# A change to a kernel

A Trainium2 kernel in raw Bass. Each change is traced through the code before it is run; then its result is given, and at the end why.

## The inputs

From the reference program:

~~~python
D_MODEL = 1024
BATCH = 1
SEQ = 512
DEPTH = 2
CTX_LEN = 256
GRID_W = 64
BLOCK = 128
WINDOW = 128
ROPE_BASE = 10000.0
EPS = 1e-6
N_MOD = 6
D_FF = 4 * D_MODEL
A_HEADS = 4
A_HEAD_DIM = D_MODEL // 8
A_WIDTH = A_HEADS * A_HEAD_DIM
A_GATES = 4 * A_HEADS
B_HEADS = 8
B_KV_HEADS = 2
B_HEAD_DIM = D_MODEL // 16
B_WIDTH = B_HEADS * B_HEAD_DIM
B_KV_WIDTH = B_KV_HEADS * B_HEAD_DIM
AB_IN = 4 * A_WIDTH + A_GATES + B_WIDTH + 2 * B_KV_WIDTH
AB_OUT = A_WIDTH + B_WIDTH
C_HEADS = 8
C_KV_HEADS = 2
C_HEAD_DIM = D_MODEL // 8
C_WIDTH = C_HEADS * C_HEAD_DIM
C_KV_WIDTH = C_KV_HEADS * C_HEAD_DIM
C_IN = C_WIDTH + 2 * C_KV_WIDTH
D_MIX = D_MODEL
HEAD_DIM = 64
A_WIDTH_2 = A_HEADS * HEAD_DIM
A_CHUNK = 128
B_DK = 64
B_DV = 64
B_WIDTH_2 = B_HEADS * B_DV
B_CONV = 4
B_CHUNK = 64
C_HEADS_2 = 4
C_DK = 32
C_DV = 64
C_KEY = C_HEADS_2 * C_DK
C_WIDTH_2 = C_HEADS_2 * C_DV
C_RANK = 16
C_TAU = 16.0
C_CHUNK = 64
D_FF_2 = 2816
ALPHA = (2.0 * DEPTH) ** 0.25
EPS_2 = 1e-5
def setup_inputs(seed=0):
    out = dict(first_inputs(seed))
    for name, value in second_inputs(seed + 1).items():
        if name != "x":
            out[name + "_2"] = value
    return out
def setup_inputs(seed=0):
    import zlib
    import numpy as np
    out = dict(_drawn_inputs(seed))
    spreads = {}
    factors = {'norm1_g': 3.129,
     'mlstm_norm_g': 8.0,
     'swa_q_norm_g': 8.0,
     'swa_k_norm_g': 8.0,
     'swa_sink': 8.0,
     'c_q_norm_g': 8.0,
     'c_k_norm_g': 8.0,
     'sgu_ln_g_2': 8.0,
     'sgu_ln_b_2': 57.543,
     'sgu_b_2': 3.502,
     'gdn_norm_g_2': 2.838,
     'gla_gate_b_2': 8.0,
     'gla_norm_g_2': 5.131}
    for name, (base, spread) in spreads.items():
        noise = np.random.default_rng([zlib.crc32(name.encode()), seed]).standard_normal(out[name].shape)
        drawn = base * np.exp(spread * noise) if base else spread * noise
        out[name] = __import__('jax').numpy.asarray(drawn.astype(out[name].dtype))
    for name, factor in factors.items():
        out[name] = (out[name] * factor).astype(out[name].dtype)
    return out
~~~

## The kernel

This version passes the check below. Parts that the changes do not touch are left out, as marked.

~~~python
from contextlib import ExitStack
import numpy as np
import concourse.bass as bass
from concourse import mybir
F32 = mybir.dt.float32
F32R = mybir.dt.float32r
ALU = mybir.AluOpType
ACT = mybir.ActivationFunctionType
AX = mybir.AxisListType.X
P = 128
D = 1024
KD = D // P
CTX = 256
SEQ = 512
TOK = CTX + SEQ
NT = TOK // P
NCT = CTX // P
NLT = SEQ // P
# ... lines 19 to 23 left out
ALL = [(0, 384), (384, 768)]
LAT = [(256, 768)]
# ... lines 26 to 45 left out
    at, out = 0, {}
    for name, cols in names:
# ... lines 48 to 63 left out
    for name, base, heads in (("self", 0, 4), ("selb", 32, 4)):
# ... lines 65 to 84 left out
def ftiles(w, cols, kt=KD):
# ... lines 86 to 100 left out
def ttiles(w, cols, kt=KD):
# ... lines 102 to 105 left out
MIX_ORDER = [0, 1, 6, 7, 2, 3, 4, 5]
# ... lines 107 to 138 left out
        self.sem = sem
        self.seen = {}
    def at(self, who, k):
        return self.seen.get(who, 0) + k + 1
    def advance(self, who, n):
        self.seen[who] = self.seen.get(who, 0) + n
    def next(self, who, step=1):
        self.seen[who] = self.seen.get(who, 0) + step
        return self.seen[who]
class Out:
    def __init__(self, bank, ready, who, freed, reuse):
        self.bank, self.ready, self.who, self.freed, self.reuse = bank, ready, who, freed, reuse
class Banks:
    def __init__(self):
        self.n, self.done, self.user = 0, {"act": 0, "dve": 0}, [None] * 8
        self.first = 0
    def take(self, who):
        bank = self.first + self.n % (8 - self.first)
# ... lines 157 to 161 left out
def program(nc, xT_d, vec_d, shared_d, first_d, second_d, gup_d, sguw_d, sgub_d, crow_d, ada_d, w_d, out_d):
    with ExitStack() as ctx:
        def sb(name, cols):
            return ctx.enter_context(nc.sbuf_tensor(name, [P, cols], F32))
        def signal(name):
            return Signal(ctx.enter_context(nc.semaphore(name)))
# ... lines 168 to 171 left out
        XH = ctx.enter_context(nc.sbuf_tensor("XH", [P, 2 * KD, TOK], F32))
        X, H = XH[:, 0:KD, :], XH[:, KD:2 * KD, :]
        H_r = nc.alloc_sbuf_tensor_at("H_r", [P, KD, TOK], F32R, offset=nc.sbuf_base - KD * TOK * 4)
        ring, ring_lo = with_rounded("ring", [P, RING, SLAB, P])
        ring_hi = ctx.enter_context(nc.sbuf_tensor("ring_hi", [P, RING, SLAB, P], F32R))
        ARENA = 24608
        arena, arena_r = with_rounded("arena", [P, ARENA])
# ... lines 179 to 181 left out
        mods = ctx.enter_context(nc.sbuf_tensor("mods", [P, 2, 2, 48], F32))
        amul = ctx.enter_context(nc.sbuf_tensor("amul", [P, 2, 2, 2, 8], F32))
        cs = ctx.enter_context(nc.sbuf_tensor("cs", [P, 8, 2], F32))
        small = sb("small", 160)
        PS = ctx.enter_context(nc.psum_tensor("PS", [P, 8, 512], F32))
        def V(name, i=0, n=1):
            return vec[:, VOFF[name][0] + i:VOFF[name][0] + i + n]
        def C(name, i=0, n=P):
            if name in SHARED_AT:
                return con[:, SHARED_AT[name] + i:SHARED_AT[name] + i + n]
            at = FIRST_AT[name] if name in FIRST_AT else SECOND_AT[name]
            return con2[:, at + i:at + i + n]
        def area(at, *dims, of=arena):
            n = int(np.prod(dims))
            assert at + n <= ARENA, (at, n)
            a = of[:, at:at + n]
            if len(dims) == 2:
                return a.rearrange("p (a b) -> p a b", a=dims[0])
            if len(dims) == 3:
                return a.rearrange("p (a b c) -> p a b c", a=dims[0], b=dims[1])
            return a
# ... lines 203 to 232 left out
        def a_link(act, ins):
            ins.then_inc(act_step.sem, 1)
            act.wait_ge(act_step.sem, act_step.next("act"))
        def v_link(dve, ins):
            ins.then_inc(dve_step.sem, 1)
            dve.wait_ge(dve_step.sem, dve_step.next("dve"))
# ... lines 239 to 495 left out
        def planned(kt, n=1):
            Planned.at += SLAB * kt // (SLAB // n)
            return (Planned.at - 1) // SLAB
        def ftile(rhs, segs, who, ev, kt=KD, post=None, late=None):
# ... lines 500 to 519 left out
        def split_input(dve, src, second, k, lo, hi):
            x, x_hi = src[:, k, lo:hi], xhi(second, k, lo, hi)
            high_part(x_hi, x).then_inc(xhi_ready.sem, 1)
            dve.wait_ge(xhi_ready.sem, xhi_ready.next("dve"))
            nc.vector.tensor_tensor(H_r[:, k, lo:hi], x, x_hi.bitcast(F32), ALU.subtract).then_inc(xlo_ready.sem, 1)
# ... lines 525 to 527 left out
        def split_dve(src, second, segs, first=0):
# ... lines 529 to 534 left out
        def copy_act(dst, scale=1.0):
# ... lines 536 to 538 left out
        def copy_square(dst, sq):
            def ev(eng, ps, lo, hi):
                nc.scalar.activation(dst(lo, hi), ps, ACT.Copy)
# ... lines 542 to 548 stand in the diff
                    if bn_sum.seen.get("pe", 0) >= 2:
                        pe.wait_ge(bn_std.sem, bn_sum.seen["pe"] - 1)
                    pe.matmul(PS[:, j, 0:src.shape[-1]], C(mat), sq, start=True, stop=True).then_inc(bn_sum.sem, 1)
                    bn_sum.advance("pe", 1)
            def act_fn(act):
                for j, (src, sq, o) in enumerate(group):
                    act.wait_ge(bn_sum.sem, bn_sum.next("act"))
                    ins = nc.scalar.activation(sq, PS[:, j, 0:src.shape[-1]], ACT.Ln, bias=V("eps1"), scale=scale)
                a_link(act, ins)
                for src, sq, o in group:
                    nc.scalar.activation(sq, sq, ACT.Exp, scale=-0.5).then_inc(bn_std.sem, 1)
            def dve_fn(dve):
                for src, sq, o in group:
                    dve.wait_ge(bn_std.sem, bn_std.next("dve"))
# ... lines 563 to 569 stand in the diff
                return nc.scalar.activation(dst(lo, hi), ps, func)
            return ev
        def copy_dve(dst):
# ... lines 573 to 748 left out
        def ada_dve(dve):
# ... lines 750 to 753 left out
            dve.wait_ge(std_ready.sem, std_ready.next("dve", len(ALL)))
            for k in range(KD):
                for i, (lo, hi) in enumerate(ALL):
                    nc.vector.tensor_tensor(H[:, k, lo:hi], X[:, k, lo:hi], root(i)[:, 0:hi - lo], ALU.mult).then_inc(norm_ready.sem, 1)
            dve.wait_ge(ada_done.sem, 1)
            for s in range(2):
                v_link(dve, nc.vector.tensor_tensor(mods[:, 0, s, 0:ADA_FIRST],
# ... lines 761 to 817 stand in the diff
            n = len(units)
            def nk(g):
                return CTX + (g["lat"][1] - g["lat"][0] if g["lat"] else 0)
# ... lines 821 to 831 left out
            def pe_fn(pe):
                for i in range(n + 3):
                    if i < n:
# ... lines 835 to 844 stand in the diff
                        g = groups[gi]
                        kts = key_tiles(g)
                        if quarter == 0:
                            pe.wait_ge(at_tc.sem, at_tc.at("pe", 4 * gi + 3))
                            if gi >= 2:
                                pe.wait_ge(at_oc.sem, at_oc.at("pe", gi - 2))
# ... lines 851 to 858 left out
                    if 2 <= i < n + 2:
# ... lines 860 to 865 left out
                        for t in range(len(kts)):
# ... lines 867 to 869 left out
                            else:
                                ins = pe.transpose(turned_ps, p_tile, C("ident"))
                        ins.then_inc(at_t.sem, 1)
# ... lines 873 to 878 stand in the diff
                        dve.wait_ge(at_s.sem, at_s.at("dve", i))
                        for c_, mask in g["masks"]:
# ... lines 881 to 886 left out
                            v_link(dve, nc.vector.tensor_scalar(col(i, 1), col(i, 0), scale, g["sinks"][j], ALU.mult, ALU.max))
# ... lines 888 to 891 left out
                    if i >= 1:
# ... lines 893 to 898 left out
                        if by_diagonal:
                            if u >= 3:
                                dve.wait_ge(at_t.sem, at_t.at("dve", u - 3))
                            nc.vector.tensor_scalar(diag(u), C("ident"), col(u, 5), None, ALU.mult).then_inc(at_n.sem, 1)
# ... lines 903 to 908 stand in the diff
                at_p.advance("dve", n)
                at_t.advance("dve", n)
            def act_fn(act):
                for i in range(n + 4):
                    if i < n:
                        g, j = units[i]
                        act.wait_ge(at_nb.sem, at_nb.at("act", i))
                        if i >= 3:
                            act.wait_ge(at_t.sem, at_t.at("act", i - 3))
                        if g["sinks"]:
                            nc.scalar.activation(col(i, 4), g["sinks"][j], ACT.Exp, bias=col(i, 2))
                        nc.scalar.activation(probs[i % 3][:, 0:nk(g)], s_all(i, g), ACT.Exp, bias=col(i, 2), scale=scale,
                                             accum_out=col(i, 3)).then_inc(at_p.sem, 1)
                    if i in beside:
                        beside[i]["act"](act)
                    if 2 <= i < n + 2:
                        u = i - 2
                        g, j = units[u]
                        gi = u // 4
                        act.wait_ge(at_t.sem, at_t.at("act", u))
                        if j == 0 and gi >= 2:
                            act.wait_ge(at_o.sem, at_o.at("act", gi - 2))
                        kt = len(key_tiles(g))
                        src = PS[:, 4:6, :].rearrange("p a b -> p (a b)")[:, 0:kt * P].rearrange("p (a b) -> p a b", a=kt)
                        nc.scalar.activation(turned[gi % 2][:, 0:kt, j * P:j * P + P], src, ACT.Copy).then_inc(at_tc.sem, 1)
                    if i == n + 3 or (i >= 10 and (i - 10) % 4 == 0):
                        gi = len(groups) - 1 if i == n + 3 else (i - 10) // 4
                        g = groups[gi]
                        act.wait_ge(at_o.sem, at_o.at("act", gi))
                        g["put"](out_of(gi).rearrange("p (h q) -> p h q", h=4)).then_inc(at_oc.sem, 1)
                at_nb.advance("act", n)
                at_t.advance("act", n)
                at_o.advance("act", len(groups))
            return pe_fn, act_fn, dve_fn
        qa, ka, oa, qb = (area(3072 * i, 4, TOK) for i in range(4))
        kb, gi, gf = area(12288, TOK), area(13056, TOK), area(13824, TOK)
        va = area(14592, 6, 4 * 129).rearrange("p t (h c) -> p t h c", h=4)
        vb = area(17688, 6, P)
# ... lines 947 to 1055 left out
        row_sq = small[:, 136:160].rearrange("p (h t) -> p h t", h=4)
# ... lines 1057 to 1065 left out
        def gates_copy_act(act):
            act.wait_ge(gt_ready.sem, 2)
            nc.scalar.activation(gt, PS[:, 0, 0:384].rearrange("p (t d h) -> p t d h", t=6, d=2)[:, :, :, 0:4], ACT.Copy)
            nc.scalar.activation(emt, PS[:, 1, 0:384].rearrange("p (t d h) -> p t d h", t=6, d=2)[:, :, :, 0:4], ACT.Exp,
                                 scale=-1.0).then_inc(gate_copied.sem, 1)
# ... lines 1071 to 1077 left out
        def gates_sum_dve(dve):
# ... lines 1079 to 1082 left out
            nc.vector.tensor_tensor(g_, g_, F_, ALU.subtract).then_inc(gate_rows.sem, 1)
# ... lines 1084 to 1108 left out
            return (q, hi - lo, q) if d == 0 else (0, q + P, q)
        ml_g, ml_diag, ml_e = signal("row_max_spread"), signal("diagonal_args_ready"), signal("decays_ready")
# ... lines 1111 to 1123 stand in the diff
            return qa[:, h, lo:hi].rearrange("p (b u c) -> p b u c", u=2, c=P)
        def mlstm_pe(pe):
            def scores(n):
                i, s = STEPS[n]
# ... lines 1128 to 1144 stand in the diff
                    pe.wait_ge(ml_e.sem, PASS_END[i - 1] + 1)
                for d, sel in enumerate(("self", "selb")):
# ... lines 1147 to 1152 left out
            for n, (i, s) in enumerate(STEPS):
# ... lines 1154 to 1161 left out
                for d in range(2):
                    a, b, _ = reach(d, s, lo, hi)
# ... lines 1164 to 1169 left out
        def mlstm_act(act):
            def squares(i):
# ... lines 1172 to 1178 stand in the diff
                    act.wait_ge(ml_diag.sem, i + 1)
                if n >= WSLOTS:
                    act.wait_ge(ml_p.sem, n - WSLOTS + 1)
                for d in range(2):
                    a, b, q = reach(d, s, lo, hi)
                    bias = gt[:, s, d, h:h + 1]
# ... lines 1185 to 1193 left out
        def mlstm_dve(dve):
# ... lines 1195 to 1223 left out
            for n, (i, s) in enumerate(STEPS):
                h, (lo, hi) = PASSES[i]
                dve.wait_ge(ml_e.sem, n + 1)
                dve.wait_ge(ml_s.sem, n + 1)
                if n == PASS_END[i] and i + 1 < len(PASSES):
                    diagonals(i + 1)
                for d in range(2):
                    a, b, _ = reach(d, s, lo, hi)
                    w = W_[:, n % WSLOTS, d, a:b]
                    ins = nc.vector.tensor_tensor(w, w, PS[:, 2 + n % 2, a:b], ALU.mult)
# ... lines 1234 to 1245 stand in the diff
            a_link(act, nc.scalar.activation(rs, rs, ACT.Ln, bias=V("eps1"), scale=1.0 / P))
            nc.scalar.activation(rs, rs, ACT.Exp, scale=-0.5).then_inc(mo_std.sem, 1)
# ... lines 1248 to 1254 stand in the diff
                for j, (a, b) in enumerate(ALL):
# ... lines 1256 to 1273 stand in the diff
                nc.vector.tensor_tensor(rows, rows, row_sq[:, h, :].unsqueeze(2).to_broadcast([P, NT, P]), ALU.mult).then_inc(mo_ht.sem, 1)
# ... lines 1275 to 1280 stand in the diff
                if blk < NCT:
                    lat, masks = None, []
                else:
                    a, b = max(blk - 1, NCT), min(blk + 2, NT)
                    lat = (a * P, b * P)
                    masks = [(CTX + (t - a) * P, m) for t, m in ((blk - 1, "neg_ge"), (blk + 1, "neg_le")) if a <= t < b]
                for kv in range(2):
                    heads = [4 * kv + j for j in range(4)]
                    half = [64 * (h % 2) for h in heads]
                    def put(ps, kv=kv, blk=blk):
                        for par in range(2):
# ... lines 1292 to 1299 stand in the diff
        def out_ahead(m, tile, first_slab):
            def weights(pe):
                return [split_tiles(pe, 1)[0:2] for _ in range(4)]
            kept = {}
            def step(seg):
                o, (lo, hi) = tile["outs"][seg], tile["segs"][seg]
                def pe_fn(pe):
                    if seg == 0:
                        if m == 0:
                            pe.wait_ge(xlo_ready.sem, Fresh.ahead)
                        kept["w"] = weights(pe)
                    if o.reuse:
                        pe.wait_ge(evac[o.reuse[0]].sem, o.reuse[1])
                    for k, (w_hi, w_lo) in enumerate(kept["w"]):
                        x_hi, x_lo = x_h(k, lo, hi)
                        for j, (w, x) in enumerate(((w_hi, x_hi), (w_hi, x_lo), (w_lo, x_hi))):
                            ins = pe.matmul(PS[:, o.bank, 0:hi - lo], w[:, 0, :], x, start=(k == 0 and j == 0), stop=(k == 3 and j == 2))
                    ins.then_inc(mm_done.sem, 1)
                    if seg == 1 and m % 2:
                        Weights.used.append((mm_done, o.ready))
                def act_fn(act):
                    if seg == 1 and m % 2:
                        high_up_to(act, first_slab + m // 2 + 4)
                def dve_fn(dve):
                    dve.wait_ge(mm_done.sem, o.ready)
                    tile["ev"](dve, PS[:, o.bank, 0:hi - lo], lo, hi).then_inc(evac["dve"].sem, 1)
                    if seg == 1 and m % 2:
                        split_up_to(dve, first_slab + m // 2 + 4)
                return dict(pe=pe_fn, act=act_fn, dve=dve_fn)
            return [step(0), step(1)]
        def attn_b():
# ... lines 1331 to 1335 left out
            beside = {}
            def split_head(k):
                def dve_fn(dve):
                    for lo, hi in ALL:
                        split_input(dve, H, False, k, lo, hi)
                    if k == 3:
                        split_up_to(dve, first_slab + 3)
                def act_fn(act):
                    if k == 3:
                        high_up_to(act, first_slab + 3)
                return dict(pe=lambda pe: None, act=act_fn, dve=dve_fn)
            for k in range(4):
                beside[k] = split_head(k)
                Fresh.at += len(ALL)
            Fresh.ahead = Fresh.at
# ... lines 1351 to 1368 stand in the diff
            t += [ftile(x_h, LAT, "act", copy_square(to_lat(qc[:, m, :]), to_lat(sqq[:, m, :]))) for m in range(8)]
            t.append(ttile(x_h, range(NT), 2, "act", copy_act(lambda lo, hi: vc[:, lo // P, :])))
            banks.first = 0
            def k_group(m):
                return norm_beside([(kc[:, m, a:b], sqk[:, m, a:b], o) for (a, b), o in zip(ALL, t[m]["outs"])], "ones", 1.0 / P, V("c_k"),
# ... lines 1374 to 1383 stand in the diff
                dve.wait_ge(rope_loaded.sem, 16)
                first_turn(dve)
            t[5]["beside_dve"] = first_dve
            return together(t, 4)
        def to_lat(dst):
            return lambda lo, hi: dst[:, lo - CTX:hi - CTX]
        def c_groups():
            out = []
            for blk in range(NLT):
# ... lines 1393 to 1402 stand in the diff
        de, be = area(10240, 512), area(10752, 512)
        qg, kg = area(11264, 512), area(11776, 512)
        rg = area(12288, 2, 512)
# ... lines 1406 to 1410 left out
        Y = H[:, :, CTX:TOK]
# ... lines 1412 to 1591 left out
        def spread(pe, dst, name, at, rows, base=0):
# ... lines 1593 to 1652 left out
        _, e1, e2, kdec = (area(4096 + 512 * i, 512) for i in range(4))
# ... lines 1654 to 2003 left out
        S = area(11264, 4, P)
# ... lines 2005 to 2008 left out
        (re_eg, re_qd, re_gt, re_gtx, re_w, re_r, re_t, re_u, re_s, re_sn, re_o) = (signal(n) for n in (
            "rec_exp_spread", "rec_qk_decayed", "rec_total_spread", "rec_total_exp", "rec_k_product", "rec_rest", "rec_solved",
            "rec_u", "rec_update", "rec_state", "rec_outputs"))
        def rec_pe(pe):
# ... lines 2013 to 2025 left out
            for n in range(4):
                cols = slice(P * n, P * n + P)
# ... lines 2028 to 2048 left out
                for g in range(2):
# ... lines 2050 to 2052 left out
                    ins.then_inc(re_o.sem, 1)
        def rec_act(act):
            act.wait_ge(re_gt.sem, re_gt.next("act"))
            nc.scalar.activation(gtot, PS[:, 1, 0:16].rearrange("p (q n) -> p q n", q=4), ACT.Exp).then_inc(re_gtx.sem, 1)
            for n in range(4):
                for g in range(2):
                    act.wait_ge(re_t.sem, re_t.next("act"))
# ... lines 2060 to 2066 stand in the diff
                dve.wait_ge(re_t.sem, re_t.next("dve"))
                if n >= 1:
# ... lines 2069 to 2087 left out
            for n in range(1, 4):
                for g in range(2):
                    dve.wait_ge(re_w.sem, re_w.next("dve"))
                    nc.vector.tensor_tensor(rr[:, 256 * g:256 * g + 256], vtok[:, n, 256 * g:256 * g + 256], PS[:, 2 * g, 0:256],
                                            ALU.subtract).then_inc(re_r.sem, 1)
                for g in range(2):
                    decay_state(n, g)
# ... lines 2095 to 2109 stand in the diff
                pe.wait_ge(mx_std.sem, mx_std.at("pe", i - 4))
# ... lines 2111 to 2118 stand in the diff
                    act.wait_ge(mx_sum.sem, mx_sum.next("act"))
                    ins = nc.scalar.activation(sq_mix[i], PS[:, i % 4, :], ACT.Ln, bias=V("eps2"), scale=1.0 / 64)
                a_link(act, ins)
                for i in group:
                    nc.scalar.activation(sq_mix[i], sq_mix[i], ACT.Exp, scale=-0.5).then_inc(mx_std.sem, 1)
# ... lines 2124 to 2134 stand in the diff
                dve.wait_ge(mx_std.sem, mx_std.next("dve"))
                v_link(dve, nc.vector.scalar_tensor_tensor(out=y, in0=y, scalar=gain, in1=sq_mix[i], op0=ALU.mult, op1=ALU.mult))
                split_input(dve, H, True, k, lo, hi)
# ... lines 2138 to 2153 left out
        def add(pe=None, act=None, dve=None, barrier=True):
            stages.append((pe, act, dve, barrier))
        def add_gemm(tiles, before=None):
            tiles[0]["input_ready"] = (xlo_ready, Fresh.need)
            def act_fn(e):
                if before:
                    before(e)
                gemm_evac(e, "act", tiles)
            add(lambda e: gemm_pe(e, tiles), act_fn, lambda e: gemm_evac(e, "dve", tiles), barrier="sums" not in tiles[-1])
        class Norms:
            affine = 0
        def add_norm(segs, eps, centred, affine, last=False):
            Norms.affine += KD * len(segs)
            def dve_fn(e):
                norm_dve(e, segs, centred, last)
            add(None, lambda e: norm_act(e, segs, eps, centred, affine), dve_fn, barrier=last)
            split_tiles_of(segs)
        def add_split(src, second, segs, first=0):
            add(None, lambda e: (high_up_to(e, Splits.high + 1), high_up_to(e, Splits.high + 1)), split_dve(src, second, segs, first), barrier=False)
            split_tiles_of(segs, first)
        add(ada_pe, lambda e: (ada_act(e), later_loads(e)), ada_dve)
        add(None, lambda e: scaled_act(e, ALL, modulate(0, 0)), lambda e: first_norm_dve(e, ALL), barrier=False)
        split_tiles_of(ALL)
        Norms.affine += KD * len(ALL)
        add_gemm(ab_plan(), before=silu_rows_act)
# ... lines 2179 to 2186 left out
        add_gemm(c_plan(), before=rope_act)
# ... lines 2188 to 2193 left out
        for l in range(2):
            add_gemm(ffn_plans(l), before=second_loads(l))
            add_norm(LAT, "eps2", True, layer_norm_affine("ln1", l))
# ... lines 2197 to 2203 stand in the diff
            add_norm(LAT, "eps2", True, layer_norm_affine("ln2", l))
            add_gemm(ffn_plans(l))
            add_norm(LAT, "eps2", True, layer_norm_affine("ln3", l), last=(l == 1))
        block = ctx.enter_context(nc.Block())
        @block.tensor
        def _(pe):
            for pe_part, _, _, barrier in stages:
                if pe_part:
                    pe_part(pe)
                if barrier:
                    end_stage(pe, "pe")
        @block.scalar
        def _(act):
            for _, act_part, _, barrier in stages:
                if act_part:
                    act_part(act)
                if barrier:
                    end_stage(act, "act")
        @block.vector
        def _(dve):
            for _, _, dve_part, barrier in stages:
                if dve_part:
                    dve_part(dve)
                if barrier:
                    end_stage(dve, "dve")
        @block.gpsimd
        def _(pool):
            ada_fetch(pool)
        @block.sync
        def _(sp):
# ... lines 2234 to 2246 left out
def kernel(**inputs):
# ... lines 2248 to 2273 left out
        for c, n, at in pieces:
# ... lines 2275 to 2295 left out
    ins, args = {}, []
    for name, arr in arrays.items():
        arr = np.ascontiguousarray(arr)
        ins[name + "_dram"] = arr
        args.append(nc.dram_tensor(name + "_dram", arr.shape, F32, kind="ExternalInput").ap())
# ... lines 2301 to 2304 left out
~~~

## The check

Each version is built for the chip and then run in the instruction-level simulator with its race detector on. The run must end, and the outputs must be finite and agree with the reference within bounds. A version can fail by a data race, a semaphore race, a deadlock, NaN or inf, wrong values, a read of memory that it has not written, or a refusal by the build. The simulator fills memory that was never written with NaN and refuses most reads of bytes that still belong to an earlier tile.

## Change 1, to the kernel above

~~~diff
--- before.py
+++ after.py
@@ -542,7 +542,7 @@
                 return nc.scalar.activation(sq(lo, hi), ps, ACT.Square)
             return ev
         bn_sum, bn_std = signal("head_sums_beside_ready"), signal("head_std_beside_ready")
-        def norm_beside(group, mat, scale, gain, rotate, turn):
+        def norm_beside(group, mat, scale, gain, rotate, turn, done=None):
             def pe_fn(pe):
                 for j, (src, sq, o) in enumerate(group):
                     pe.wait_ge(evac["act"].sem, o.freed)
@@ -563,7 +563,9 @@
                     ins = nc.vector.scalar_tensor_tensor(out=src, in0=src, scalar=gain, in1=sq, op0=ALU.mult, op1=ALU.mult)
                 v_link(dve, ins)
                 for t, tmp in turn:
-                    rotate(dve, t, tmp)
+                    ins = rotate(dve, t, tmp)
+                if done:
+                    ins.then_inc(done.sem, 1)
             return pe_fn, act_fn, dve_fn
         def func_act(dst, func):
             def ev(eng, ps, lo, hi):
@@ -761,57 +763,14 @@
                                                     PS[:, 6, 0:2 * ADA_FIRST].rearrange("p (m s) -> p m s", s=2)[:, :, s],
                                                     V("ada_b", 0, ADA_FIRST), ALU.add))
                 gain(0, s, 0)
-        hn_sq, hn_sum = signal("head_squares_ready"), signal("head_sums_ready")
-        hn_std, hn_done = signal("head_std_ready"), signal("head_normed")
-        HSQ, HRS = 4, 8
-        def head_norm(items, at):
-            sq = [area(at + 512 * i, 512) for i in range(HSQ)]
-            rs = [area(at + 512 * (HSQ + i), 512) for i in range(HRS)]
-            per = -(-len(items) // -(-len(items) // HRS))
-            def width(it):
-                return it[0].shape[-1]
-            def act_fn(act):
-                for g in range(0, len(items), per):
-                    group = range(g, min(g + per, len(items)))
-                    for i in group:
-                        if i >= HSQ:
-                            act.wait_ge(hn_sum.sem, hn_sum.at("act", i - HSQ))
-                        nc.scalar.activation(sq[i % HSQ][:, 0:width(items[i])], items[i][0], ACT.Square).then_inc(hn_sq.sem, 1)
-                    for i in group:
-                        act.wait_ge(hn_sum.sem, hn_sum.at("act", i))
-                        if i >= HRS:
-                            act.wait_ge(hn_done.sem, hn_done.at("act", i - HRS))
-                        it = items[i]
-                        ins = nc.scalar.activation(rs[i % HRS][:, 0:width(it)], PS[:, i % 8, 0:width(it)], ACT.Ln, bias=V(it[4]), scale=it[3])
-                    a_link(act, ins)
-                    for i in group:
-                        r = rs[i % HRS][:, 0:width(items[i])]
-                        nc.scalar.activation(r, r, ACT.Exp, scale=-0.5).then_inc(hn_std.sem, 1)
-                hn_sum.advance("act", len(items))
-                hn_done.advance("act", len(items))
-            def pe_fn(pe):
-                for i, it in enumerate(items):
-                    pe.wait_ge(hn_sq.sem, hn_sq.at("pe", i))
-                    if i >= 8:
-                        pe.wait_ge(hn_std.sem, hn_std.at("pe", i - 8))
-                    pe.matmul(PS[:, i % 8, 0:width(it)], C(it[2]), sq[i % HSQ][:, 0:width(it)], start=True, stop=True).then_inc(hn_sum.sem, 1)
-                hn_sq.advance("pe", len(items))
-                hn_std.advance("pe", len(items))
-            def dve_fn(dve):
-                for i, (src, dst, _, _, _, gain, extra) in enumerate(items):
-                    r = rs[i % HRS][:, 0:src.shape[-1]]
-                    dve.wait_ge(hn_std.sem, hn_std.at("dve", i))
-                    ins = nc.vector.scalar_tensor_tensor(out=dst, in0=src, scalar=gain, in1=r, op0=ALU.mult, op1=ALU.mult)
-                    if extra is not None:
-                        v_link(dve, ins)
-                        ins = nc.vector.tensor_tensor(dst, dst, extra, ALU.mult)
-                    ins.then_inc(hn_done.sem, 1)
-                hn_std.advance("dve", len(items))
-            return pe_fn, act_fn, dve_fn
         at_s, at_nb, at_p = signal("scores_ready"), signal("minus_max_ready"), signal("exp_ready")
         at_n, at_t, at_tc = signal("probs_normed"), signal("probs_turned"), signal("turned_probs_copied")
         at_o, at_oc = signal("head_outputs_ready"), signal("head_outputs_copied")
-        def attention(groups, scale, p_at, pt_at, by_diagonal, beside={}):
+        at_q, at_k = signal("query_halves_ready"), signal("key_halves_ready")
+        def halve(dve, x, x_hi, x_lo, done):
+            v_link(dve, nc.vector.tensor_copy(x_hi, x))
+            nc.vector.tensor_tensor(x_lo, x, x_hi.bitcast(F32), ALU.subtract).then_inc(done.sem, 1)
+        def attention(groups, scale, p_at, pt_at, by_diagonal, beside={}, halving={}):
             units = [(g, j) for g in groups for j in range(4)]
             probs = [area(p_at + 768 * i, 768) for i in range(3)]
             turned = [area(at, 6, 512) for at in pt_at]
@@ -835,10 +794,19 @@
                         g, j = units[i]
                         if i >= 2:
                             pe.wait_ge(at_p.sem, at_p.at("pe", i - 2))
-                        ins = pe.matmul(PS[:, 2 * (i % 2), 256:512], g["q"][j], g["k"][j][:, 0:CTX], start=True, stop=True)
+                        if j == 0:
+                            pe.wait_ge(at_q.sem, g["q_need"])
+                            pe.wait_ge(at_k.sem, g["k_need"])
+                        (q_hi, q_lo), (k_hi, k_lo) = g["q"][j], g["k"][j]
+                        spans = [(PS[:, 2 * (i % 2), 256:512], 0, CTX)]
                         if g["lat"]:
                             lo, hi = g["lat"]
-                            ins = pe.matmul(PS[:, 2 * (i % 2) + 1, 0:hi - lo], g["q"][j], g["k"][j][:, lo:hi], start=True, stop=True)
+                            spans.append((PS[:, 2 * (i % 2) + 1, 0:hi - lo], lo, hi))
+                        for out, lo, hi in spans:
+                            pe.matmul(out, q_hi, k_hi[:, lo:hi], start=True, stop=False)
+                            pe.matmul(out, q_hi, k_lo[:, lo:hi], start=False, stop=False)
+                        for out, lo, hi in spans:
+                            ins = pe.matmul(out, q_lo, k_hi[:, lo:hi], start=False, stop=True)
                         ins.then_inc(at_s.sem, 1)
                     if i >= 6:
                         gi, quarter = (i - 6) // 4, (i - 6) % 4
@@ -873,6 +841,8 @@
                 for s_, c_ in ((at_p, n), (at_n, n), (at_tc, n), (at_oc, len(groups))):
                     s_.advance("pe", c_)
             def dve_fn(dve):
+                if -1 in halving:
+                    halving[-1](dve)
                 for i in range(n + 1):
                     if i < n:
                         g, j = units[i]
@@ -903,6 +873,8 @@
                         else:
                             nc.vector.tensor_scalar(probs[u % 3][:, 0:nk(g)], probs[u % 3][:, 0:nk(g)], col(u, 5), None,
                                                     ALU.mult).then_inc(at_n.sem, 1)
+                    if i in halving:
+                        halving[i](dve)
                     if i in beside:
                         beside[i]["dve"](dve)
                 at_s.advance("dve", n)
@@ -1111,13 +1083,6 @@
         ml_s, ml_w, ml_p = signal("mlstm_scores_ready"), signal("weighted_scores_ready"), signal("mlstm_step_summed")
         ml_free, ml_h = signal("num_den_used"), signal("mlstm_pass_done")
         mo_std, mo_ht, mo_t = signal("mlstm_row_std_ready"), signal("mlstm_rows_normed"), signal("mlstm_rows_turned")
-        ml_halved = signal("mlstm_head_halved")
-        qa_lo, ka_lo = area(0, 4, TOK, of=arena_r), area(3072, 4, TOK, of=arena_r)
-        def memory_high(h):
-            return H_r[:, 2 * (h % 2), :], H_r[:, 2 * (h % 2) + 1, :]
-        def halve_memory(dve, x, x_hi, x_lo):
-            v_link(dve, nc.vector.tensor_copy(x_hi, x))
-            nc.vector.tensor_tensor(x_lo, x, x_hi.bitcast(F32), ALU.subtract).then_inc(ml_halved.sem, 1)
         def diag_buf(d, s):
             return H[:, 6 + d, P * s:P * s + P]
         def head_rows(h, lo, hi):
@@ -1128,17 +1093,8 @@
                 h, (lo, hi) = PASSES[i]
                 if n >= 2:
                     pe.wait_ge(ml_w.sem, n - 1)
-                out, keys = PS[:, 2 + n % 2, 0:hi - lo], slice(P * s, P * s + P)
-                if h == 0:
-                    ins = pe.matmul(out, ka[:, h, keys], qa[:, h, lo:hi], start=True, stop=True)
-                else:
-                    if s == 0 and lo == 0:
-                        pe.wait_ge(ml_halved.sem, 2 * h)
-                    q_hi, k_hi = memory_high(h)
-                    pe.matmul(out, k_hi[:, keys], q_hi[:, lo:hi], start=True, stop=False)
-                    pe.matmul(out, k_hi[:, keys], qa_lo[:, h, lo:hi], start=False, stop=False)
-                    ins = pe.matmul(out, ka_lo[:, h, keys], q_hi[:, lo:hi], start=False, stop=True)
-                ins.then_inc(ml_s.sem, 1)
+                pe.matmul(PS[:, 2 + n % 2, 0:hi - lo], ka[:, h, P * s:P * s + P], qa[:, h, lo:hi],
+                          start=True, stop=True).then_inc(ml_s.sem, 1)
             def spread(i):
                 h, (lo, hi) = PASSES[i]
                 if i >= 1:
@@ -1172,7 +1128,7 @@
                 h, (lo, hi) = PASSES[i]
                 act.wait_ge(ml_h.sem, i + 1)
                 for t in range(lo // P, hi // P):
-                    nc.scalar.activation(H[:, 5, P * t:P * t + P], qa[:, h, P * t:P * t + P], ACT.Square, accum_out=row_sq[:, h, t:t + 1])
+                    nc.scalar.activation(H[:, h, P * t:P * t + P], qa[:, h, P * t:P * t + P], ACT.Square, accum_out=row_sq[:, h, t:t + 1])
             for n, (i, s) in enumerate(STEPS):
                 h, (lo, hi) = PASSES[i]
                 if s == 0:
@@ -1234,12 +1190,15 @@
                 ins.then_inc(ml_w.sem, 1)
                 if s == 0 and i >= 1:
                     divide(i - 1)
-                if lo and h < 3 and s == 2:
-                    halve_memory(dve, qa[:, h + 1, :], memory_high(h + 1)[0], qa_lo[:, h + 1, :])
-                if lo and h < 3 and s == 3:
-                    halve_memory(dve, ka[:, h + 1, :], memory_high(h + 1)[1], ka_lo[:, h + 1, :])
             divide(len(PASSES) - 1)
-        kd = area(3072, 2, TOK)
+        kd_lo, kd_hi = area(3072, 2, TOK, of=arena_r), area(15360, 2, TOK, of=arena_r)
+        qb_lo = area(9216, 4, TOK, of=arena_r)
+        def query_high(blk):
+            return area(21536 + 512 * blk, 4, P, of=arena_r)
+        def halve_queries(dve, blk):
+            cols = slice(P * blk, P * blk + P)
+            halve(dve, qb[:, :, cols], query_high(blk), qb_lo[:, :, cols], at_q)
+        mo_put = signal("mlstm_rows_out")
         dup_ready, dup_copied = signal("keys_doubled"), signal("doubled_keys_copied")
         def mlstm_out_act(act):
             rs = small[:, 136:160]
@@ -1248,7 +1207,7 @@
             act.wait_ge(dup_ready.sem, 1)
             for n in range(2):
                 for j, (a, b) in enumerate(ALL):
-                    ins = nc.scalar.activation(kd[:, n, a:b], PS[:, 4 + 2 * n + j, 0:b - a], ACT.Copy)
+                    ins = nc.scalar.activation(kd_hi[:, n, a:b], PS[:, 4 + 2 * n + j, 0:b - a], ACT.Copy)
             ins.then_inc(dup_copied.sem, 1)
         def mlstm_out_pe(pe):
             for n in range(2):
@@ -1256,18 +1215,20 @@
                     ins = pe.matmul(PS[:, 4 + 2 * n + j, 0:b - a], C(f"dup{n}"), kb[:, a:b], start=True, stop=True)
             ins.then_inc(dup_ready.sem, 1)
             for h in range(4):
-                if h == 2:
-                    pe.wait_ge(dup_copied.sem, 1)
+                if h >= 2:
+                    pe.wait_ge(mo_put.sem, h - 1)
                 pe.wait_ge(mo_ht.sem, h + 1)
                 for t in range(NT):
-                    ins = pe.transpose(PS[:, 2 * h + t // 3, P * (t % 3):P * (t % 3) + P], qa[:, h, P * t:P * t + P], C("ident"))
+                    ins = pe.transpose(PS[:, 2 * (h % 2) + t // 3, P * (t % 3):P * (t % 3) + P], qa[:, h, P * t:P * t + P], C("ident"))
                 ins.then_inc(mo_t.sem, 1)
         def mlstm_out_dve(dve):
             def put(h):
                 dve.wait_ge(mo_t.sem, h + 1)
                 for j, (a, b) in enumerate(ALL):
-                    nc.vector.scalar_tensor_tensor(out=H[:, h, a:b], in0=PS[:, 2 * h + j, 0:b - a], scalar=V("mlstm_g", h),
-                                                   in1=oa[:, h, a:b], op0=ALU.mult, op1=ALU.mult)
+                    ins = nc.vector.scalar_tensor_tensor(out=H[:, h, a:b], in0=PS[:, 2 * (h % 2) + j, 0:b - a], scalar=V("mlstm_g", h),
+                                                         in1=oa[:, h, a:b], op0=ALU.mult, op1=ALU.mult)
+                ins.then_inc(mo_put.sem, 1)
+            halve_queries(dve, 0)
             dve.wait_ge(mo_std.sem, 1)
             for h in range(4):
                 rows = qa[:, h, :].rearrange("p (t c) -> p t c", c=P)
@@ -1275,6 +1236,11 @@
                 if h >= 1:
                     put(h - 1)
             put(3)
+        def low_keys(dve, n):
+            dve.wait_ge(dup_copied.sem, 1)
+            for j, (a, b) in enumerate(ALL):
+                ins = nc.vector.tensor_tensor(kd_lo[:, n, a:b], PS[:, 4 + 2 * n + j, 0:b - a], kd_hi[:, n, a:b].bitcast(F32), ALU.subtract)
+            ins.then_inc(at_k.sem, 1)
         def b_groups():
             out = []
             for blk in range(NT):
@@ -1292,8 +1258,9 @@
                             ins = nc.scalar.activation(H[64 * par:64 * par + 64, 4 + 2 * kv:6 + 2 * kv, blk * P:blk * P + P],
                                                        ps[:, par::2, :], ACT.Copy)
                         return ins
-                    out.append(dict(q=[qb[o:o + 64, h // 2, blk * P:blk * P + P] for h, o in zip(heads, half)],
-                                    k=[kd[o:o + 64, kv, :] for o in half], v=lambda kt, kv=kv: vb[:, kt, 64 * kv:64 * kv + 64],
+                    out.append(dict(q=[(query_high(blk)[o:o + 64, h // 2, :], qb_lo[o:o + 64, h // 2, blk * P:blk * P + P])
+                                       for h, o in zip(heads, half)],
+                                    k=[(kd_hi[o:o + 64, kv, :], kd_lo[o:o + 64, kv, :]) for o in half], q_need=blk + 1, k_need=kv + 1, v=lambda kt, kv=kv: vb[:, kt, 64 * kv:64 * kv + 64],
                                     lat=lat, masks=masks, sinks=[V("sink", h) for h in heads], put=put, m=64))
             return out
         FILL_FROM = 4
@@ -1351,18 +1318,39 @@
             for m, t in enumerate(tiles):
                 for seg, fn in enumerate(out_ahead(m, t, first_slab)):
                     beside[FILL_FROM + 2 * m + seg] = fn
-            return attention(b_groups(), 64 ** -0.5, 0, (4608, 12288), False, beside)
+            halving = {-1: lambda dve: low_keys(dve, 0), 1: lambda dve: low_keys(dve, 1)}
+            for blk in range(1, NT):
+                halving[8 * blk - 3] = lambda dve, blk=blk: halve_queries(dve, blk)
+            return attention(b_groups(), 64 ** -0.5, 0, (4608, 12288), False, beside, halving)
         qc = area(0, 8, 512)
         kc = area(4096, 2, TOK)
         vc = area(5632, 6, 256)
         sqk, sqq = area(7168, 2, TOK), area(8704, 8, 512)
         turn_c = [area(12800 + 512 * i, 512) for i in range(2)]
+        qc_lo, kc_lo, kc_hi = area(0, 8, 512, of=arena_r), area(4096, 2, TOK, of=arena_r), area(15616, 2, TOK, of=arena_r)
+        turned_c, c_high = signal("first_queries_turned"), signal("first_high_parts_ready")
+        def group_queries(gi, q):
+            blk, kv = gi // 2, gi % 2
+            return q[:, 4 * kv:4 * kv + 4, P * blk:P * blk + P]
+        def group_high(gi):
+            return area(17152 if gi == 0 else 18464 + 512 * gi, 4, P, of=arena_r)
+        def first_high_act(act):
+            act.wait_ge(turned_c.sem, 1)
+            for kv in range(2):
+                nc.scalar.activation(kc_hi[:, kv, :], kc[:, kv, :], ACT.Copy)
+            nc.scalar.activation(group_high(0), group_queries(0, qc), ACT.Copy).then_inc(c_high.sem, 1)
+        def low_keys_c(dve, kv):
+            nc.vector.tensor_tensor(kc_lo[:, kv, :], kc[:, kv, :], kc_hi[:, kv, :].bitcast(F32), ALU.subtract).then_inc(at_k.sem, 1)
+        def first_low_dve(dve):
+            dve.wait_ge(c_high.sem, 1)
+            low_keys_c(dve, 0)
+            nc.vector.tensor_tensor(group_queries(0, qc_lo), group_queries(0, qc), group_high(0).bitcast(F32), ALU.subtract).then_inc(at_q.sem, 1)
         def rotate_c(dve, t, tmp):
             sin = C("sin128", 0, 512)
             nc.vector.tensor_tensor(tmp[0:64], t[64:128], sin[64:128], ALU.mult)
             v_link(dve, nc.vector.tensor_tensor(tmp[64:128], t[0:64], sin[0:64], ALU.mult))
             v_link(dve, nc.vector.tensor_tensor(t, t, C("cos128", 0, 512), ALU.mult))
-            nc.vector.tensor_tensor(t, t, tmp, ALU.add)
+            return nc.vector.tensor_tensor(t, t, tmp, ALU.add)
         def c_plan():
             banks.first = 2
             t = [ftile(x_h, ALL, "act", copy_square(to(kc[:, m, :]), to(sqk[:, m, :]))) for m in range(2)]
@@ -1374,10 +1362,11 @@
                                    rotate_c, [(kc[:, m, CTX:TOK], turn_c[0])])
             def q_group(m):
                 return norm_beside([(qc[:, i, :], sqq[:, i, :], t[2 + i]["outs"][0]) for i in (m, m + 1)], "ones", 1.0 / P, V("c_q"),
-                                   rotate_c, [(qc[:, m + i, :], turn_c[i]) for i in range(2)])
+                                   rotate_c, [(qc[:, m + i, :], turn_c[i]) for i in range(2)], done=turned_c if m == 2 else None)
             for at, g in ((4, k_group(0)), (5, k_group(1)), (6, q_group(0)), (7, q_group(2)), (8, q_group(4))):
                 t[at]["beside_pe"], t[at + 1]["beside_act"], t[at + 1]["beside_dve"] = g
-            last_pe, t[10]["beside_act"], t[10]["beside_dve"] = q_group(6)
+            last_pe, last_act, t[10]["beside_dve"] = q_group(6)
+            t[10]["beside_act"] = lambda act: (last_act(act), first_high_act(act))
             t[10]["beside_pe_at"] = {3: last_pe}
             first_turn = t[5]["beside_dve"]
             def first_dve(dve):
@@ -1393,10 +1382,14 @@
                 for kv in range(2):
                     def put(ps, kv=kv, blk=blk):
                         return nc.scalar.activation(H[:, 4 * kv:4 * kv + 4, CTX + blk * P:CTX + blk * P + P], ps, ACT.Copy)
-                    out.append(dict(q=[qc[:, 4 * kv + j, blk * P:blk * P + P] for j in range(4)], k=[kc[:, kv, :]] * 4,
-                                    v=lambda kt, kv=kv: vc[:, kt, P * kv:P * kv + P], lat=(CTX, TOK), masks=[], sinks=None, put=put, m=P))
+                    gi = 2 * blk + kv
+                    out.append(dict(q=[(group_high(gi)[:, j, :], group_queries(gi, qc_lo)[:, j, :]) for j in range(4)],
+                                    k=[(kc_hi[:, kv, :], kc_lo[:, kv, :])] * 4, q_need=NT + gi + 1, k_need=2 + kv + 1, v=lambda kt, kv=kv: vc[:, kt, P * kv:P * kv + P], lat=(CTX, TOK), masks=[], sinks=None, put=put, m=P))
             return out
-        attn_c = attention(c_groups(), P ** -0.5, 7168, (9472, 12544), False)
+        halving_c = {-1: first_low_dve, 0: lambda dve: low_keys_c(dve, 1)}
+        for grp in range(1, 2 * NLT):
+            halving_c[4 * grp - 3] = lambda dve, grp=grp: halve(dve, group_queries(grp, qc), group_high(grp), group_queries(grp, qc_lo), at_q)
+        attn_c = attention(c_groups(), P ** -0.5, 7168, (9472, 12544), False, halving=halving_c)
         up_, vp_ = area(0, 2, 512), area(1024, 2, 512)
         qkv = area(2048, 12, 512)
         zp = area(8192, 4, 512)
@@ -2060,7 +2053,6 @@
                     if n >= 1:
                         act.wait_ge(re_o.sem, re_o.at("act", 2 * n - 2 + g))
                     nc.scalar.activation(uu[:, 256 * g:256 * g + 256], PS[:, 2 * g, 256:512], ACT.Copy).then_inc(re_u.sem, 1)
-            re_o.advance("act", 8)
         def rec_dve(dve):
             def decay_state(n, g):
                 qs = slice(2 * g, 2 * g + 2)
@@ -2095,15 +2087,17 @@
                 if n < 3:
                     for g in range(2):
                         update_state(n, g)
-            dve.wait_ge(re_o.sem, re_o.next("dve", 8))
-            for p in range(4):
-                nc.vector.tensor_copy(Y[:, 2 + p, :], PS[:, 4 + p, :])
-        mx_sq, mx_sum, mx_std = (signal(n) for n in ("mix_squares_ready", "mix_sums_ready", "mix_roots_ready"))
+            (lo, hi), = LAT
+            for k in MIX_ORDER[:2]:
+                split_input(dve, H, True, k, lo, hi)
+        mx_sq, mx_sum, mx_std, mx_out = (signal(n) for n in ("mix_squares_ready", "mix_sums_ready", "mix_roots_ready", "recurrence_outputs_used"))
         sq_mix = [area(SC + 512 * i, 512) for i in range(6)]
         def mix_first_sums_pe(pe):
             for i in range(4):
                 pe.wait_ge(mx_sq.sem, mx_sq.next("pe"))
                 pe.matmul(PS[:, i, :], C("blk64"), sq_mix[i], start=True, stop=True).then_inc(mx_sum.sem, 1)
+            pe.wait_ge(mx_sq.sem, mx_sq.at("pe", 1))
+            pe.wait_ge(mx_out.sem, mx_out.next("pe", 4))
         def mix_last_sums_pe(pe):
             for i in range(4, 6):
                 pe.wait_ge(mx_sq.sem, mx_sq.next("pe"))
@@ -2111,8 +2105,11 @@
                 pe.matmul(PS[:, i - 4, :], C("blk64"), sq_mix[i], start=True, stop=True).then_inc(mx_sum.sem, 1)
             mx_std.advance("pe", 6)
         def mix_act(act):
-            for i in range(6):
+            for i in range(2):
                 nc.scalar.activation(sq_mix[i], Y[:, MIX_ORDER[2 + i], :], ACT.Square).then_inc(mx_sq.sem, 1)
+            act.wait_ge(re_o.sem, re_o.next("act", 8))
+            for i in range(2, 6):
+                nc.scalar.activation(sq_mix[i], PS[:, 2 + MIX_ORDER[2 + i], :], ACT.Square).then_inc(mx_sq.sem, 1)
             high_up_to(act, Splits.high + 1)
             for group in (range(4), range(4, 6)):
                 for i in group:
@@ -2124,11 +2121,13 @@
             high_up_to(act, Splits.high + 1)
         def mix_dve(dve, l):
             (lo, hi), = LAT
-            for k in MIX_ORDER[:2]:
-                split_input(dve, H, True, k, lo, hi)
-            for k in MIX_ORDER[2:]:
+            dve.wait_ge(re_o.sem, re_o.next("dve", 8))
+            for k in MIX_ORDER[4:]:
+                nc.vector.tensor_tensor(Y[:, k, :], PS[:, 2 + k, :], zp[:, k - 2, :], ALU.mult).then_inc(mx_out.sem, 1)
+            for k in MIX_ORDER[2:4]:
                 dve.wait_ge(mx_sq.sem, mx_sq.next("dve"))
-                ins = nc.vector.tensor_tensor(Y[:, k, :], Y[:, k, :], rg[:, k - 6, :] if k >= 6 else zp[:, k - 2, :], ALU.mult)
+                ins = nc.vector.tensor_tensor(Y[:, k, :], Y[:, k, :], rg[:, k - 6, :], ALU.mult)
+            mx_sq.advance("dve", 4)
             v_link(dve, ins)
             for i, k in enumerate(MIX_ORDER[2:]):
                 y, gain = Y[:, k, :], V("gla_g" if k >= 6 else "gdn_g", l)
@@ -2197,7 +2196,7 @@
             add_gemm(in_plan(l), before=third_loads(l))
             add(form_pe, form_act, form_dve)
             add(lambda e, l=l: (units_pe(e, l), solve_pe(e)), lambda e, l=l: (compact(e, 3), units_act(e, l), solve_act(e)), lambda e, l=l: solve_dve(e, l))
-            add(rec_pe, rec_act, rec_dve)
+            add(rec_pe, rec_act, rec_dve, barrier=False)
             add(mix_first_sums_pe, mix_act, lambda e, l=l: mix_dve(e, l), barrier=False)
             split_tiles_of(LAT)
             add_gemm(mix_plan())
~~~

### Trace

1. Hunks in order.
- `norm_beside` gains `done`, incremented by the last rotate instruction.
- `head_norm` and its four semaphores go. `at_q`, `at_k` and `halve` arrive, and `attention` takes `halving`.
- Scores become three products per span, in banks 0 to 3.
- DVE runs `halving[-1]` before its loop and `halving[i]` inside it.
- The mLSTM head halving (`ml_halved`) goes. Its square scratch moves from `H[:, 5]` to `H[:, h]`.
- `kd` becomes `kd_hi`/`kd_lo`. `query_high` and `qb_lo` arrive. mLSTM row transposes go to banks 0 to 3 behind `mo_put`.
- `b_groups` and `attn_b` pass pairs and needs.
- C attention does the same with `turned_c`, `c_high`, `kc_hi`, `kc_lo` and `group_high`.
- The recurrence loses its final copies and its barrier. The mix reads banks 4 to 7 directly, with a new `mx_out`.

2. `done`. Only `q_group(2)` passes it, with `rotate_c`, which now returns its last add. Other callers leave `done` None, so a rotate returning None is harmless. The increment sits on the later of two turns on one DVE queue.

3. Score products. Can interleaved groups clear each other? The spans are `PS[:, 2*(i%2), 256:512]` and `PS[:, 2*(i%2)+1, ...]`, two different banks. Each span has one start, one middle and one stop product. The Trainium skill's clearing reaches only the bank being written. Widths stay within 512, both operands are F32R, and their partitions match, in B the same `o:o+64`.

4. B queries. `halve_queries(0)` in `mlstm_out_dve` brings `at_q` to 1; blocks 1 to 5 run at DVE trips 5, 13, 21, 29, 37.
- Unit 0 needs 1, unit 8 needs 2 (trip 5), unit 40 needs 6 (trip 37).
- Before its halving, trip 5 on DVE waits for the scores of unit 5 and for `at_p` of unit 4, so PE at unit 8 closes no cycle.
- `query_high(5)` is 24096 to 24608, exactly `ARENA`.
- Block columns of `qb_lo` overwrite only their own columns of `qb`, after both reads; `v_link` separates copy and subtract.

5. B keys. `kd_hi` is 15360 to 16896, over `va` (14592 to 17688), and clear of `vb` (from 17688) and of turned probabilities (12288 to 15360). Could the ACT write meet a PE read of `va`? ACT waits for `dup_ready`, which PE raises after all its reads of `va`. `kd_lo`, 3072 to 4608, lies between `probs` (ending 2304) and the turned area at 4608.

6. Key banks. `low_keys(0)` reads banks 4 and 5 before DVE trip 0. PE's first transpose into them needs a later `at_n`.
- `low_keys(1)` reads 6 and 7 at trip 1. PE output at i = 6 needs `at_tc` of unit 3, whose normalisation follows trip 1 on DVE.
- Filling matmuls start at `FILL_FROM = 4`. By then PE has passed unit 1's transposes, whose `at_n` is issued at trip 2.
- Unit 4 needs `at_k` 2, supplied at trip 1.

7. mLSTM output transposes. Heads 0 and 1 use banks 0-1 and 2-3. Head 2 waits for `mo_put` 1 and head 3 for 2, matching `put(0)` and `put(1)`. `put(0)` runs after head 1's row multiplication and waits only for `mo_t` 1, so nothing is circular. Keys in banks 4 to 7 survive.

8. Square scratch `H[:, h]`. DVE later writes the same rows in `put`, after `mo_std`, which ACT raises after all its squares on a FIFO queue. Diagonals stay in rows 6 and 7. `scores` drops the `ml_halved` wait together with its only increments.

9. C attention. ACT waits for `turned_c` 1, then fills `kc_hi` (15616 to 17152) and `group_high(0)` (17152 to 17664), clear of `turn_c` (ending 13824).
- By then both key groups and query heads 0 to 3 are turned: DVE parts at tiles 5 to 8, ACT's wait at tile 10.
- `at_k` after B is 2; the C needs are 3 and 4, supplied at -1 and 0. `at_q` after B is 6; group gi needs 7+gi, supplied at -1 for group 0 and at 4gi-3 (1, ..., 25) for groups 1 to 7.
- Group 7 ends at 18464+3584+512 = 22560. The second turned area ends at 15616, where `kc_hi` starts.

10. Recurrence counts. `rec_act` uses `re_o.at("act", ...)` without advancing, and `mix_act` takes `next("act", 8)`. PE raises 2 per n, 8 in all. Layer 1 therefore starts from 8 on both ACT and DVE. `mx_sq`: PE takes 4, waits for the sixth via `at("pe", 1)`, then takes 2 more; DVE takes 2 and advances 4. `mx_out` takes 4 against four increments.

11. Removed barrier, PSUM. Mix sums write banks 0 to 3 after `mx_sq`. Does a recurrence reader still hold bank 0 or 2? DVE's `rr` reads precede `re_r`, and ACT's `uu` copies precede its squares on the same queue and feed PE's last outputs. PE cannot write banks 4 to 7 in the following matmuls before `mx_sq` 6 and `mx_out` 4.

12. Removed barrier, SBUF. The first two squares write `sq_mix[0]` and `[1]`, and `split_input` writes `xhi(True, 0..1)`, while PE may still be in recurrence step 3. The value of `SC`, the body of `xhi` and most of the recurrence buffers are left out, so an overlap can be neither shown nor excluded. Rows `Y[:, 6:8]` are not written in the printed recurrence lines.

13. Banks 4 to 7 in the mix. After `re_o` 8, ACT squares `PS[:, 2 + MIX_ORDER[2 + i], :]`, banks 4, 5, 6, 7. DVE multiplies `PS[:, 2 + k, :]` in the same bank order. Nothing orders the two engines. They are both reads, and the values stay intact in a memory-order sense. The Trainium skill's PSUM page counts two engines reading one bank and quadrant at once as a collision on hardware. Whether the race detector counts read against read is not settled by any printed line. Legality holds: one PSUM input each.

14. Mix data order. DVE writes `Y[:, 2:6]` from PSUM while ACT no longer reads those rows. Rows 6 and 7 are overwritten after `mx_sq` 1 and 2. `v_link` on row 7's product comes after all earlier products on the same queue.

15. Weighing. Counts, offsets and waits close throughout. What remains is the simultaneous ACT and DVE reading of banks 4 to 7, a possible bank conflict, followed by the unseen placement of `sq_mix` and `xhi`. No finding gives wrong values or a cycle. The riskiest new access is that direct read of the output banks; `mx_out.next("pe", 4)` and `mx_sq.at("pe", 1)` protect it against PE, and two reads do not change data. The forecast is a pass, with a data race the likeliest failure.

Verdict before the run: it passes the check (chance of passing: 66 in 100).

### Result

The version failed with a data race.

~~~text
PsumBankConflict: PSUM bank conflict (core 0): DVE READ(PS) and the earlier Activation READ(PS) both use PSUM bank 4, partitions 0-31, and nothing orders them: the earlier instruction is Activation instruction #1335 and engine DVE is only synchronized with Activation instructions through #1332.
Prior Instruction I-21881 : ACT Activation wait:S[rec_outputs]>=8 out=[dt.float32@arena_set+15872:[[24608, 128], [1, 512]]] in=[dt.float32@PS_set+2048:[[4096, 128], [1, 512]], 0, 1, 0] func=ActivationFunctionType.Square  update:S[mix_squares_ready]++1
Current Instruction I-27551 : DVE TensorTensor wait:S[rec_outputs]>=8 out=[dt.float32@XH_set+7936:[[12288, 128], [1, 512]]] in=[dt.float32@PS_set+2048:[[4096, 128], [1, 512]], dt.float32@arena_set+8192:[[24608, 128], [1, 512]]] op=AluOpType.mult  update:S[recurrence_outputs_used]++1
~~~

## Trying a fix

Step 13 found this. Square #1335 reads PS+2048, bank 4 (four banks of 512), and I-27551 multiplies the same bank into H row 2 (XH+7936). Both wait only for rec_outputs 8. The four DVE products each need their square's mx_sq count, 3 to 6.

~~~diff
--- before.py
+++ after.py
@@ -2123,5 +2123,6 @@
             (lo, hi), = LAT
             dve.wait_ge(re_o.sem, re_o.next("dve", 8))
-            for k in MIX_ORDER[4:]:
+            for i, k in enumerate(MIX_ORDER[4:]):
+                dve.wait_ge(mx_sq.sem, mx_sq.at("dve", i + 2))
                 nc.vector.tensor_tensor(Y[:, k, :], PS[:, 2 + k, :], zp[:, k - 2, :], ALU.mult).then_inc(mx_out.sem, 1)
             for k in MIX_ORDER[2:4]:
~~~

Each DVE product now follows the ACT square of its own bank. The waits are seen plus 3 to 6; the two next calls and advance 4 still total 6, so layer 1 starts right. ACT's six squares wait for nothing that these products supply, so no cycle forms. The v_link still follows the products. The remaining risk is a later overlap, likely in left-out lines, that this stop hid. A pass is expected. Chance of passing: 86 in 100.

The patched version passed the check.

The pass confirms that one `mx_sq` count per bank orders the two readers; the patched version was not run on a chip. It cures the fault with each product behind the square of its own bank. A product may still run beside the square of a later bank, but the products of rows 6 and 7, which stand after the PSUM loop, now come after all six squares.

## Why change 1 failed

The PSUM page states the deciding rule: two engines on one bank and quadrant at once collide, reads against reads included. Before the change DVE alone read these banks, through `nc.vector.tensor_copy(Y[:, 2 + p, :], PS[:, 4 + p, :])`, and the stage barrier came before ACT squared the copies. On a chip, nothing prevented the failing version's reads from overlapping, and the page measured mostly wrong data for such readers.

The trace in hindsight. Step 13 reached the exact pair and wrote "Nothing orders the two engines", then left it open: "Whether the race detector counts read against read is not settled by any printed line." The stated check names data races without saying whether a PSUM bank conflict counts as one. The page that step cited counts reads as well, so with two equal waits and one bank order a race was the better forecast.

Step 15's "Counts, offsets and waits close throughout" is false of the waits, since none stands between the ACT squares and the DVE products of banks 4 to 7. Its "No finding gives wrong values" is false for the chip: the page says that colliding readers mostly get wrong data. Step 13's "the values stay intact in a memory-order sense" and step 15's "two reads do not change data" speak of what the bank holds, not of what the readers receive, so they were no ground for a pass. `mx_out` and `mx_sq.at("pe", 1)` hold back PE and do nothing between ACT and DVE.

Step 12's other worry, the unseen placement of `sq_mix` and `xhi`, was not what stopped the run, and the patched version passed with that placement unchanged.

To carry over. When a change lets two of TensorE, ScalarE and VectorE access one PSUM bank and quadrant, at whatever addresses, look for a wait or barrier that orders the two accesses, directly or through another engine. A shared wait on the TensorE producer does not order ScalarE and VectorE against each other, and two reads that overlap in time collide too.
